# A change to a kernel

A Trainium2 kernel in Tile for eight cores. Each change is traced through the code before it is run; then its result is given, and at the end why.

## The inputs

From the reference program:

~~~python
D_MODEL = 1024
BATCH = 1
SEQ = 1024
DEPTH = 1
CONV_DIM = D_MODEL
CONV_KERNEL = 31
SSM_EXPAND = 2
SSM_DIM = SSM_EXPAND * D_MODEL
SSM_HEAD_DIM = 64
SSM_HEADS = SSM_DIM // SSM_HEAD_DIM
SSM_GROUPS = 4
SSM_STATE = 128
SSM_CONV = 4
SSM_CHUNK = 128
SSM_BC = 2 * SSM_GROUPS * SSM_STATE
FFN_DIM = 2816
FFN_CONV = 3
DN_ALPHA = (2 * DEPTH) ** 0.25
DN_BETA = (8 * DEPTH) ** -0.25
LN_EPS = 1e-5
RMS_EPS = 1e-5
IN_SIZES = (2 * CONV_DIM, SSM_DIM, SSM_DIM + SSM_BC, SSM_HEADS, D_MODEL, D_MODEL)
IN_DIM = sum(IN_SIZES)
kernel_name = "hybrid_conformer_ssd_deepnorm"
~~~

The reference program's inputs, by name, type and shape, before any split over the cores:

~~~text
x: bfloat16 [1, 1024, 1024]
ln_in_g: bfloat16 [1024]
ln_in_b: bfloat16 [1024]
w_in: bfloat16 [1, 1024, 9248]
conv_dw_w: bfloat16 [1, 31, 1024]
conv_dw_b: bfloat16 [1, 1024]
conv_ln_g: bfloat16 [1, 1024]
conv_ln_b: bfloat16 [1, 1024]
w_conv_out: bfloat16 [1, 1024, 1024]
ssm_conv_w: bfloat16 [1, 4, 3072]
ssm_conv_b: bfloat16 [1, 3072]
ssm_dt_bias: bfloat16 [1, 32]
ssm_a_log: bfloat16 [1, 32]
ssm_d: bfloat16 [1, 32]
ssm_norm_w: bfloat16 [1, 2048]
w_ssm_out: bfloat16 [1, 2048, 1024]
w_o: bfloat16 [1, 1024, 1024]
ln1_g: bfloat16 [1, 1024]
ln1_b: bfloat16 [1, 1024]
w_ffn_up: bfloat16 [1, 1024, 5632]
ffn_dw_w: bfloat16 [1, 3, 5632]
ffn_dw_b: bfloat16 [1, 5632]
w_ffn_down: bfloat16 [1, 2816, 1024]
ln2_g: bfloat16 [1, 1024]
ln2_b: bfloat16 [1, 1024]
~~~

## The kernel

This version passes the check below. Parts that the changes do not touch are left out, as marked.

~~~python
import contextlib
import concourse.bass as bass
import concourse.tile as tile
from concourse import mybir
from concourse.replica_groups import get_cc_xor_peer_info
from concourse.libnrt import PhysicalAddress, get_dma_mask_from_physical, logical_to_physical_core_id
BF = mybir.dt.bfloat16
F32 = mybir.dt.float32
ACT = mybir.ActivationFunctionType
OP = mybir.AluOpType
ALL8 = ("core_a", "core_b", "hbm")
ALPHA = 2.0 ** 0.25
EPS = 1e-5
def input_shard_spec():
    return {
        "x": (None, ALL8, None),
        "conv_dw_w": (None, None, ALL8),
        "conv_dw_b": (None, ALL8),
        "ssm_dt_bias": (None, ALL8),
        "ssm_a_log": (None, ALL8),
        "ssm_d": (None, ALL8),
    }
def kernel(tc, ins, outs):
    nc = tc.nc
    ins = {k: v[tuple([slice(None)] * len(v.shape))] for k, v in ins.items()}
    out = outs[0]
    groups = [list(range(8))]
    pid = nc.partition_id()
    es = contextlib.ExitStack()
    with es:
        cst = es.enter_context(tc.sbuf_pool(name="cst", bufs=1))
        wp = es.enter_context(tc.sbuf_pool(name="wp", bufs=1))
        big = es.enter_context(tc.sbuf_pool(name="big", bufs=1))
        wk = es.enter_context(tc.sbuf_pool(name="wk", bufs=2))
        psA = es.enter_context(tc.psum_pool(name="psA", bufs=2))
        psV = es.enter_context(tc.psum_pool(name="psV", bufs=2))
        psB = es.enter_context(tc.psum_pool(name="psB", bufs=2))
        psC = es.enter_context(tc.psum_pool(name="psC", bufs=2))
        def sync_after(ins_, tgt):
            tc.add_manual_dep(ins_.ins, tgt.ins.name,
                              mybir.DependencyInfo(mybir.DependencyClass.Sync, mybir.DependencyReason.DATA),
                              reason="order")
        def mm(*a, **k):
            return tc.keep_in_program_order(nc.tensor.matmul(*a, **k))
        keep = tc.keep_in_program_order
        def tp(*a):
            return tc.keep_in_program_order(nc.tensor.transpose(*a))
        xo = cst.tile([128, 1024], BF, name="xo")
        for q in range(2):
            (nc.sync, nc.scalar)[q].dma_start(out=xo[:, q * 512:(q + 1) * 512], in_=ins["x"][0][:, q * 512:(q + 1) * 512])
        rowL = cst.tile([16, 128], BF, name="rowL")
        for q, nm in enumerate(("ln_in_g", "ln_in_b")):
            tc.keep_in_program_order((nc.sync, nc.scalar)[q].dma_start(out=rowL[q * 8:q * 8 + 8, :], in_=ins[nm].rearrange("(k p) -> k p", p=128)))
        ones = cst.tile([128, 128], BF, name="ones")
        nc.vector.memset(ones[:], 1.0)
        ident = cst.tile([128, 128], BF, name="ident")
        pair = cst.tile([128, 128], F32, name="pair")
        nc.vector.memset(pair[:], 0.0)
        ule = cst.tile([128, 128], BF, name="ule")
        ggt = cst.tile([128, 128], BF, name="ggt")
        nc.gpsimd.affine_select(out=ident[:], in_=ones[:], pattern=[[-1, 128]], compare_op=OP.is_equal,
                                fill=0.0, base=0, channel_multiplier=1)
        nc.gpsimd.affine_select(out=ule[:], in_=ones[:], pattern=[[1, 128]], compare_op=OP.is_ge,
                                fill=0.0, base=0, channel_multiplier=-1)
        nc.gpsimd.affine_select(out=ggt[:], in_=ones[:], pattern=[[-1, 128]], compare_op=OP.is_gt,
                                fill=0.0, base=0, channel_multiplier=1)
        zer = cst.tile([128, 512], BF, name="zer")
        nc.vector.memset(zer[:], 0.0)
        mhalf = cst.tile([128, 8], F32, name="mhalf")
        nc.vector.memset(mhalf[:], -0.5)
        def rows(name, parts, width):
            return cst.tile([parts, width], BF, name=name)
        def vecs(name, src, blocks, nrow):
            v = cst.tile([128, len(blocks), nrow], F32, name=name)
            pt = psB.tile([128, len(blocks), nrow], BF, name="pt_" + name, tag="pb")
            for b, (o, m) in enumerate(blocks):
                tp(pt[:m, b, :], src[:, o:o + m], ident[:nrow, :nrow])
            if all(m == 128 for _, m in blocks):
                nc.vector.tensor_copy(v[:], pt[:])
            else:
                for b, (o, m) in enumerate(blocks):
                    nc.vector.tensor_copy(v[:m, b], pt[:m, b])
            return v
        dtb = cst.tile([128, 4], BF, name="dtb")
        alg = cst.tile([128, 4], BF, name="alg")
        tc.keep_in_program_order(nc.scalar.dma_start(out=dtb[:], in_=ins["ssm_dt_bias"][0].partition_broadcast(128)))
        tc.keep_in_program_order(nc.scalar.dma_start(out=alg[:], in_=ins["ssm_a_log"][0].partition_broadcast(128)))
        rowC = rows("rowC", 33, 128)
        nc.vector.memset(rowC[:], 0.0)
        nc.scalar.dma_start(out=rowC[0:31, :], in_=ins["conv_dw_w"][0])
        nc.scalar.dma_start(out=rowC[32:33, :], in_=ins["conv_dw_b"])
        gB = (pid // 2) * 128
        w_in = ins["w_in"][0].rearrange("(k p) c -> p k c", p=128)
        wdt = wp.tile([128, 8, 4], BF, name="wdt")
        wall = wp.tile([128, 8 * 1280], BF, name="wall", tag="slW")
        wpos = [0]
        def ldw(off, n, after=None):
            t = wall[:, wpos[0]:wpos[0] + 8 * n].rearrange("p (k c) -> p k c", k=8)
            wpos[0] += 8 * n
            d_ = nc.sync.dma_start(out=t, in_=w_in[:, :, bass.ds(off, n)])
            if after is not None:
                sync_after(d_, after)
            return t
        oBC = gB + (pid % 2) * 512
        wX = [ldw(pid * 256 + 4096, 128)]
        wBC = ldw(oBC + 6144, 128)
        rowS = rows("rowS", 5, 384)
        scw = ins["ssm_conv_w"][0]
        scb = ins["ssm_conv_b"]
        for r_, n_, v_ in ((0, 4, scw), (4, 1, scb)):
            nc.sync.dma_start(out=rowS[r_:r_ + n_, 0:256], in_=v_[:, bass.ds(pid * 256, 256)])
            nc.sync.dma_start(out=rowS[r_:r_ + n_, 256:384], in_=v_[:, bass.ds(oBC + 2048, 128)])
        nc.sync.dma_start(out=wdt[:], in_=w_in[:, :, bass.ds(pid * 4 + 7168, 4)])
        sA = big.tile([128, 24, 128], BF, name="sA", tag="xA")
        rA = big.tile([128, 24, 128], BF, name="rA", tag="xB")
        sV, sG = sA[:, 0:8], sA[:, 8:24].rearrange("p (S i) f -> p S i f", i=2)
        rV, rG = rA[:, 0:8], rA[:, 8:24].rearrange("p (S i) f -> p S i f", i=2)
        sB = big.tile([128, 8, 2, 128], BF, name="sB")
        rB = big.tile([128, 8, 2, 128], BF, name="rB")
        KORD = [(0, 4), (1, 5), (2, 6), (3, 7)]
        KPOS = {k: (pi, kk) for pi, ks in enumerate(KORD) for kk, k in enumerate(ks)}
        sT = big.tile([128, 4, 2, 128], BF, name="sT", tag="xH")
        rT = wp.tile([128, 4, 8, 2, 128], BF, name="rT", tag="slH")
        def hT(k, a, b):
            pi, kk = KPOS[k]
            return rT[:, pi, a:b, kk, :]
        def open_cc(sems, shared):
            es2 = contextlib.ExitStack()
            cc = es2.enter_context(tc.collective(replica_groups=groups, sems=sems, shared_outs=shared))
            return es2, cc
        def exchange(cc, q, dst, src, **kw):
            cc.remote_dma_broadcast_einops(dst, src, remote_sem=cc.sems[q], **kw)
            cc.wait_inc(cc.sems[q], 16, acquire=[dst])
            return cc.last_trigger
        bcT = big.tile([128, 2, 1024], BF, name="bcT", tag="slK")
        cx1, cc = open_cc(8, [rT[:], rA[:], rB[:], bcT[:]])
        mv = cst.tile([128, 3, 2], F32, name="mv")
        ve = cst.tile([128, 3], F32, name="ve")
        rstd = cst.tile([128, 3], F32, name="rstd")
        nmr = cst.tile([128, 3], F32, name="nmr")
        def ln_halves(src, i, dst, act=True):
            st = wk.tile([128, 2, 6], F32, name="bnst", bufs=4)
            for q in range(2):
                nc.vector.bn_stats(out=st[:, q], in_=src[q])
            nc.vector.bn_aggr(out=mv[:, i], in_=st[:].rearrange("p a b -> p (a b)"))
            nc.vector.tensor_scalar(ve[:, i:i + 1], mv[:, i, 1:2], EPS, None, OP.add)
            nc.gpsimd.tensor_tensor(rstd[:, i:i + 1], ve[:, i:i + 1], mhalf[:, 0:1], OP.pow)
            nc.vector.scalar_tensor_tensor(nmr[:, i:i + 1], mv[:, i, 0:1], -1.0, rstd[:, i:i + 1], OP.mult, OP.mult)
            if act:
                nc.scalar.activation(dst[:, 0:512], src[0], ACT.Identity, bias=nmr[:, i:i + 1], scale=rstd[:, i:i + 1])
            else:
                nc.vector.tensor_scalar(dst[:, 0:512], src[0], rstd[:, i:i + 1], nmr[:, i:i + 1], OP.mult, OP.add)
            nc.vector.tensor_scalar(dst[:, 512:1024], src[1], rstd[:, i:i + 1], nmr[:, i:i + 1], OP.mult, OP.add)
        def gather_T(src, dst, ring, q0, g_, b_):
            pth = [psB.tile([128, 4, 128], BF, name=f"pt_h{q}", tag="pb") for q in range(2)]
            for k in (0, 4, 1, 5, 2, 6, 3, 7):
                tp(pth[k // 4][:, k % 4], src[:, k * 128:(k + 1) * 128], ident[:])
            for pi in range(4):
                nc.scalar.activation(dst[:, pi, 0], pth[0][:, pi], ACT.Identity, bias=b_(pi), scale=g_(pi))
                nc.vector.tensor_scalar(dst[:, pi, 1], pth[1][:, pi], g_(pi + 4), b_(pi + 4), OP.mult, OP.add)
                last_ = exchange(cc, q0 + pi, ring[:, pi], dst[:, pi], repeat="R p k f -> S p R k f")
            return last_
        def busy(n):
            pw_ = psC.tile([128, 512], F32, name="pwarm", tag="pc")
            for _ in range(n):
                mm(pw_[:], ones[:], zer[:], start=True, stop=True)
        busy(8)
        xn = big.tile([128, 1024], BF, name="xn")
        vL = vecs("vL", rowL, [(0, 128)], 16)
        e32 = cst.tile([128, 32], BF, name="e32")
# ... lines 171 to 173 left out
        ln_halves([xo[:, 0:512], xo[:, 512:1024]], 0, xn, act=False)
        lastT = gather_T(xn, sT, rT, 0, lambda k: vL[:, 0, k:k + 1], lambda k: vL[:, 0, 8 + k:9 + k])
        def late(eng=None, **kw):
            sync_after((eng or nc.sync).dma_start(**kw), lastT)
        wX.append(ldw(pid * 256 + 4224, 128, lastT))
        wG = ldw(pid * 128 + 1024, 128, lastT)
        wA = ldw(pid * 128, 128, lastT)
        dsk = cst.tile([128, 4], BF, name="dsk")
        late(nc.gpsimd, out=dsk[:], in_=ins["ssm_d"][0].partition_broadcast(128))
        rowM = rows("rowM", 48, 128)
        RM = {}
        r = 0
        for nm, n in (("conv_ln_g", 8), ("conv_ln_b", 8), ("ssm_norm_w", 16), ("ln1_g", 8), ("ln1_b", 8)):
# ... lines 187 to 194 left out
        wsv = ins["w_ssm_out"][0].rearrange("(k p) c -> p k c", p=128)
        wso = [None, wp.tile([128, 8, 1024], BF, name="wso1", tag="slB")]
        wco = wp.tile([128, 8, 1024], BF, name="wco", tag="slC")
        busy(6)
        psw = psB.tile([128, 3, 2, 2], F32, name="psw", tag="pb")
        psb = psB.tile([128, 8], F32, name="psb", tag="pb")
# ... lines 201 to 209 left out
        vB = cst.tile([128, 4], F32, name="vB")
        nc.vector.tensor_copy(vB[:], psb[:, 0:4])
        e64 = cst.tile([128, 64], BF, name="e64")
        for g in range(2):
            nc.vector.tensor_copy(e64[g * 64:g * 64 + 64, :], ident[g * 64:g * 64 + 64, g * 64:g * 64 + 64])
        vSb = cst.tile([128, 12], BF, name="vSb")
        nc.vector.tensor_copy(vSb[:], psw[:].rearrange("p q j g -> p (q j g)"))
        dsw = wp.tile([128, 12, 64], BF, name="dsw")
        nc.vector.tensor_tensor(dsw[:], e64[:].unsqueeze(1).to_broadcast([128, 12, 64]),
                                vSb[:].unsqueeze(2).to_broadcast([128, 12, 64]), OP.mult)
        pcw = psB.tile([128, 4, 8], F32, name="pcw", tag="pb")
# ... lines 221 to 224 left out
        vCb = cst.tile([128, 32], BF, name="vCb")
        nc.vector.tensor_copy(vCb[:], pcw[:].rearrange("p g k -> p (g k)"))
        dcw = wp.tile([128, 32, 32], BF, name="dcw")
        nc.vector.tensor_tensor(dcw[:], e32[:].unsqueeze(1).to_broadcast([128, 32, 32]),
                                vCb[:].unsqueeze(2).to_broadcast([128, 32, 32]), OP.mult)
        def proj(w, c0, half, between=None):
            ps = psA.tile([128, 512], F32, name="ps", tag="pa")
            for k in range(8):
                mm(ps[:], w[:, k, c0:c0 + 128], hT(k, half * 4, half * 4 + 4), start=(k == 0), stop=(k == 7))
                if between is not None:
                    next(between, None)
            return ps
        def h8(ap):
            return ap.rearrange("p (a b) -> p a b", b=64)
        def hs8(half):
            return slice(half * 64, half * 64 + 64)
        rawt = big.tile([128, 3, 1028], BF, name="rawt", tag="slI")
        raw = [rawt[:, q] for q in range(3)]
        cvd = [big.tile([128, 1024], BF, name=f"cvd{q}") for q in range(4)]
# ... lines 244 to 246 left out
        RsT = wp.tile([128, 3, 2, 1026], BF, name="RsT", tag="slA")
        Rs = [RsT[:, q] for q in range(3)]
        def stack2(q):
            for g in range(2):
                for s_ in range(2):
                    d_ = (nc.sync, nc.gpsimd)[s_].dma_start(out=Rs[q][s_ * 64:s_ * 64 + 64, g, :], in_=raw[q][g * 64:g * 64 + 64, s_:s_ + 1026])
            return d_
        def stack(dst, src, n, engs):
            for g in range(4):
                for s_ in range(4):
                    engs[s_ % 2].dma_start(out=dst[s_ * 32:s_ * 32 + 32, g, 0:n], in_=src[g * 32:g * 32 + 32, s_:s_ + n])
        def evac_raw(q, half, ps, act=False):
            dst = raw[q][:, 3 + half * 512:3 + half * 512 + 512]
            if act:
                return nc.scalar.copy(dst, ps[:])
            return nc.vector.tensor_copy(dst, ps[:])
        eal = cst.tile([128, 4], F32, name="eal")
        nc.scalar.activation(eal[:], alg[:], ACT.Exp)
        psr = {}
        for q in (2, 0):
            for half in range(2):
                pool, tg = ((psV, "pv"), (psA, "pa"))[q // 2]
                psr[q, half] = pool.tile([128, 512], F32, name="psr", tag=tg)
        pdt = psB.tile([128, 8, 4], F32, name="pdt", tag="pb")
        mm(pdt[:].rearrange("p a b -> p (a b)"), ones[:], zer[:, 0:32], start=True, stop=False, skip_group_check=True)
        for pi, ks in enumerate(KORD):
            for c in range(8):
                for k in ks:
                    mm(pdt[:, c], hT(k, c, c + 1).rearrange("p a f -> p (a f)"), wdt[:, k], start=False, stop=(pi == 3 and k == ks[1]),
                       skip_group_check=True)
            for q in (2, 0):
                for half in range(2):
                    for k in ks:
                        mm(psr[q, half][:], (wBC if q == 2 else wX[0])[:, k, :], hT(k, half * 4, half * 4 + 4),
                           start=(pi == 0 and k == ks[0]), stop=(pi == 3 and k == ks[1]), skip_group_check=True)
        dtr = cst.tile([128, 8, 4], F32, name="dtr")
        dt = cst.tile([128, 8, 4], F32, name="dt")
        t1 = cst.tile([128, 8, 4], F32, name="dt_t1")
        abf = cst.tile([128, 8, 4], BF, name="abf")
        nc.vector.tensor_tensor(dtr[:], pdt[:], dtb[:].unsqueeze(1).to_broadcast([128, 8, 4]), OP.add)
        nc.vector.scalar_tensor_tensor(t1[:], dtr[:], -1.0, dtr[:], OP.mult, OP.max)
        nc.scalar.activation(t1[:], t1[:], ACT.Exp, scale=-1.0)
        nc.scalar.activation(t1[:], t1[:], ACT.Ln, bias=1.0)
        for q in (2, 0):
            for half in range(2):
                e_ = evac_raw(q, half, psr[q, half], act=(half == 1))
                if half == 0:
                    tc.keep_in_program_order(e_)
            stack2(q)
        nc.vector.scalar_tensor_tensor(dt[:], dtr[:], 0.0, t1[:], OP.max, OP.add)
        nc.vector.scalar_tensor_tensor(abf[:], dt[:], -1.0, eal[:].unsqueeze(1).to_broadcast([128, 8, 4]), OP.mult, OP.mult)
        evac_raw(1, 0, proj(wX[1], 0, 0))
        pds = psB.tile([128, 2, 32], F32, name="pds", tag="pb")
        mm(pds[:, 0], ggt[:], abf[:].rearrange("p a b -> p (a b)"), start=True, stop=True)
        mm(pds[:, 1], ones[:], abf[:].rearrange("p a b -> p (a b)"), start=True, stop=True)
        dse = cst.tile([128, 2, 32], F32, name="dse")
        nc.scalar.activation(dse[:], pds[:], ACT.Exp)
        dsx = cst.tile([128, 8, 4], F32, name="dsx")
        nc.vector.tensor_tensor(dsx[:], dt[:], dse[:, 0].rearrange("p (a b) -> p a b", b=4), OP.mult)
        EE = big.tile([128, 2, 8, 512], BF, name="EE", tag="slE")
        E, EA = EE[:, 0], EE[:, 1]
        def decays():
            for c in range(8):
                ar = wk.tile([128, 4, 128], BF, name="ar", tag="wA", bufs=4)
                nc.vector.tensor_tensor(ar[:], ule[:].unsqueeze(1).to_broadcast([128, 4, 128]),
                                        abf[:, c].unsqueeze(2).to_broadcast([128, 4, 128]), OP.mult)
                for (L, D) in ((ggt, E), (ones, EA)):
                    if c == 0 and D is EA:
                        continue
                    pe = psC.tile([128, 512], F32, name="pe", tag="pc")
                    mm(pe[:], L[:], ar[:].rearrange("p a b -> p (a b)"), start=True, stop=True)
                    nc.scalar.activation(D[:, c], pe[:], ACT.Exp)
                    yield
        def taps4(q, half):
            ps = psV.tile([128, 512], F32, name="psv", tag="pv")
            for j in range(2):
                for g in range(2):
                    mm(ps[g * 64:g * 64 + 64, :], dsw[:, q * 4 + j * 2 + g], Rs[q][:, g, half * 512 + 2 * j:half * 512 + 2 * j + 512],
                       start=(j == 0), stop=(j == 1), skip_group_check=True)
            return ps
        def conv4(q):
            for half in range(2):
                ps = taps4(q, half)
                nc.scalar.activation(cvd[q][:, half * 512:half * 512 + 512], ps[:], ACT.Silu, bias=vB[:, q:q + 1])
        bcp = big.tile([128, 1024], BF, name="bcp", tag="slN")
        def swap_bc():
            for half in range(2):
                ps = taps4(2, half)
                nc.vector.tensor_scalar(bcp[:, half * 512:half * 512 + 512], ps[:], vB[:, 2:3], None, OP.add)
            for arm in tc.SwitchCoreId([mybir.EngineType.Pool], n=256):
                pa = arm.pa
                peer = get_cc_xor_peer_info(arm.logical, 1, node_id_4=arm.node_id_4)
                slot = bcT[:, arm.logical % 2]
                me_ = get_dma_mask_from_physical(pa.phys, pa.phys)
                cc.remote_dma(slot, bcp[:], remote_sem=cc.sems[7], pid=peer.peer_pid, routing_id=peer.peer_routing_id,
                              dma_engine_mask=peer.peer_dma_mask)
                cc.remote_dma(slot, bcp[:], remote_sem=cc.sems[7], pid=pa.pnc, routing_id=pa.rid, dma_engine_mask=me_)
                cc.wait_inc(cc.sems[7], peer.peer_dma_mask.bit_count() + me_.bit_count(), acquire=[bcT[:]])
        dec = decays()
        evac_raw(1, 1, proj(wX[1], 0, 1, dec))
        stack2(1)
        swap_bc()
        pg0 = proj(wG, 0, 0, dec)
        for _ in dec:
            pass
        conv4(0)
        def zgate(j, half, between):
            pz = proj(wZ, j * 128, half, between)
            nc.scalar.activation(sB[:, :, j, hs8(half)], h8(pz[:]), ACT.Silu)
        vpad = big.tile([128, 1056], BF, name="vpad", tag="slO")
        nc.vector.memset(vpad[:, 0:30], 0.0)
        nc.vector.memset(vpad[:, 1054:1056], 0.0)
        def glu_half(half):
            pg = pg0 if half == 0 else proj(wG, 0, half)
            sg = wk.tile([128, 512], BF, name="sg", tag="wB", bufs=2)
            nc.scalar.activation(sg[:], pg[:], ACT.Tanh, scale=0.5)
            nc.vector.tensor_scalar(sg[:], sg[:], 0.5, 0.5, OP.mult, OP.add)
            yield
            pa = proj(wA, 0, half)
            nc.vector.tensor_tensor(vpad[:, 30 + half * 512:30 + half * 512 + 512], pa[:], sg[:], OP.mult)
            yield
        gl = [glu_half(0), glu_half(1)]
        next(gl[0])
        BT, CT = cvd[2], cvd[3]
        for half in range(2):
            for q in (3, 2):
                hs_ = slice(half * 512, half * 512 + 512)
                sil = tc.keep_in_program_order(nc.scalar.activation(cvd[q][:, hs_], bcT[:, q - 2, hs_], ACT.Silu))
                if half == 0 and q == 3:
                    swapped = sil
        wZ = ldw(pid * 256 + 2048, 256, swapped)
        for k, (w_, v_) in enumerate(((wso[1], wsv[:, 8:16]), (wco, ins["w_conv_out"][0].rearrange("(k p) c -> p k c", p=128)))):
            sync_after(nc.sync.dma_start(out=w_[:], in_=v_), swapped)
        next(gl[0])
        conv4(1)
        next(gl[1])
        M = E.rearrange("p c (h l) -> p c h l", l=128)
        CS = EA.rearrange("p c (h l) -> p c h l", l=128)
        for c in range(1, 8):
            nc.gpsimd.tensor_tensor(CS[:, c], CS[:, c], CT[:, c * 128:(c + 1) * 128].unsqueeze(1).to_broadcast([128, 4, 128]), OP.mult)
        Bt = big.tile([128, 8, 128], BF, name="Bt", tag="slN")
        pt = psB.tile([128, 8, 128], BF, name="pt_b", tag="pb")
# ... lines 389 to 391 left out
        cbm = big.tile([128, 8, 128], BF, name="cbm", tag="slM")
        for g in range(2):
            pc = psC.tile([128, 4, 128], F32, name="pcb", tag="pc")
            for c in range(4):
                cs = slice((g * 4 + c) * 128, (g * 4 + c + 1) * 128)
                mm(pc[:, c], BT[:, cs], CT[:, cs], start=True, stop=True)
            nc.vector.tensor_tensor(cbm[:, g * 4:g * 4 + 4], pc[:], ule[:].unsqueeze(1).to_broadcast([128, 4, 128]), OP.mult)
        next(gl[1])
        Rv = wp.tile([128, 4, 1052], BF, name="Rv", tag="slD")
        stack(Rv, vpad, 1052, (nc.sync, nc.gpsimd))
        wso[0] = wp.tile([128, 8, 1024], BF, name="wso0", tag="slA")
        nc.sync.dma_start(out=wso[0][:], in_=wsv[:, 0:8])
        def late3(**kw):
            sync_after(nc.sync.dma_start(**kw), swapped)
        wGa = ldw(pid * 128 + 7200, 128, swapped)
        wGb = ldw(pid * 128 + 8224, 128, swapped)
        hown = big.tile([128, 4, 2, 2, 64], BF, name="hown")
        for hh in range(2):
            for kk in range(2):
                late3(out=hown[:, :, kk, hh, :], in_=rT[:, :, bass.ds(pid // 2 + hh * 4, 1), kk, bass.ds((pid % 2) * 64, 64)].rearrange("p a o f -> p a (o f)"))
        bc = {}
        bcol = cst.tile([128, 4, 512], BF, name="bcol")
        for i_, nm in enumerate(("ln1_g", "ln1_b", "ln2_g", "ln2_b")):
            for n in range(2):
                late3(out=bcol[n * 64:n * 64 + 64, i_], in_=ins[nm].flatten()[n * 512:n * 512 + 512].partition_broadcast(64))
            bc[nm] = bcol[:, i_]
        for nm in ("ln1_g", "ln1_b"):
            nc.gpsimd.tensor_scalar(bc[nm], bc[nm], ALPHA, 0.0, OP.mult, OP.add)
        nc.gpsimd.tensor_scalar(hown[:], hown[:], ALPHA, 0.0, OP.mult, OP.add)
        xdt = big.tile([128, 8, 256], BF, name="xdt", tag="slJ")
        xTt = big.tile([128, 2, 16, 64], BF, name="xTt", tag="slX")
        xds = big.tile([128, 8, 256], BF, name="xds", tag="slK")
        def scale_x(eng, D_, src, w_, c4):
            eng.tensor_tensor(D_[:, c4 * 4:c4 * 4 + 4].rearrange("p c (h q) -> p (c h) q", q=64), src,
                              w_[:, c4 * 4:c4 * 4 + 4].rearrange("p c h -> p (c h)").unsqueeze(2).to_broadcast([128, 16, 64]), OP.mult)
        for c4 in range(2):
            pt = psB.tile([128, 4, 256], BF, name="pt_xx", tag="pb")
            for c in range(4):
                for j in range(2):
                    cc_ = (c4 * 4 + c) * 128
                    tp(pt[:, c, j * 128:(j + 1) * 128], cvd[j][:, cc_:cc_ + 128], ident[:])
            px = pt[:].rearrange("p c (h q) -> p (c h) q", q=64)
            scale_x(nc.vector, xds, px, dsx, c4)
            nc.scalar.copy(xTt[:, c4], px)
            scale_x(nc.gpsimd, xdt, xTt[:, c4], dt, c4)
        S = big.tile([128, 8, 256], BF, name="S", tag="slL")
        def chain():
            for c in range(7):
                ps = psC.tile([128, 256], F32, name="pst", tag="pc")
                mm(ps[:], Bt[:, c], xds[:, c], start=True, stop=True)
                if c == 0:
                    nc.vector.tensor_copy(S[:, 1], ps[:])
                else:
                    for h in range(4):
                        hs = slice(h * 64, h * 64 + 64)
                        nc.vector.scalar_tensor_tensor(S[:, c + 1, hs], S[:, c, hs], dse[:, 1, c * 4 + h:c * 4 + h + 1], ps[:, hs], OP.mult, OP.add)
                for c_ in ((0, 1) if c == 0 else (c + 1,)):
                    keep(nc.vector.tensor_tensor(M[:, c_], M[:, c_], cbm[:, c_].unsqueeze(1).to_broadcast([128, 4, 128]), OP.mult))
                if c > 0:
                    yield
                    yield
                    yield
                    yield
        ch = chain()
        for j in range(2):
            for half in range(2):
                zgate(j, half, ch)
        for _ in ch:
            pass
        ddk = wp.tile([128, 2, 128], BF, name="ddk")
        dskf = cst.tile([128, 2], F32, name="dskf")
        for hh in range(2):
            nc.vector.tensor_copy(dskf[hh * 64:hh * 64 + 64, :], dsk[hh * 64:hh * 64 + 64, :].rearrange("p (j h) -> p j h", h=2)[:, :, hh])
        for j in range(2):
            nc.vector.tensor_scalar(ddk[:, j], ident[:], dskf[:, j:j + 1], None, OP.mult)
        for c4 in range(2):
            for j in range(2):
                py = psC.tile([128, 512], F32, name="py", tag="pc")
                mm(py[:], ddk[:, j], cvd[j][:, c4 * 512:c4 * 512 + 512], start=True, stop=False, skip_group_check=True)
                for c in range(4):
                    ci = c4 * 4 + c
                    for (L_, D_) in ((xdt, M), (S, CS)):
                        if ci == 0 and L_ is S:
                            continue
                        for hh in range(2):
                            h = j * 2 + hh
                            mm(py[hh * 64:hh * 64 + 64, c * 128:(c + 1) * 128], L_[:, ci, h * 64:h * 64 + 64], D_[:, ci, h],
                               start=False, stop=(ci == 0 or L_ is S), skip_group_check=True)
                nc.vector.tensor_tensor(sB[:, :, j, hs8(c4)], h8(py[:]), sB[:, :, j, hs8(c4)], OP.mult)
        exchange(cc, 4, rB[:], sB[:], rearrange="R p S i f -> S p R i f")
        vM = vecs("vM", rowM, [(0, 128)], 48)
        vF = vecs("vF", rowF, [(0, 128), (128, 128), (256, 96), (352, 128), (480, 128), (608, 96)], 4)
        def VM(nm, k):
            return vM[:, 0, RM[nm] + k:RM[nm] + k + 1]
        pcv = [psV.tile([128, 512], F32, name="psc", tag="pv") for _ in range(2)]
        for half in range(2):
            for st_ in range(8):
                for g in range(4):
                    mm(pcv[half][g * 32:g * 32 + 32, :], dcw[:, g * 8 + st_],
                       Rv[:, g, half * 512 + 4 * st_:half * 512 + 4 * st_ + 512],
                       start=(st_ == 0), stop=(st_ == 7), skip_group_check=True)
            dst = sV[:, :, hs8(half)]
            if half == 0:
                nc.scalar.activation(dst, h8(pcv[half][:]), ACT.Identity, bias=vB[:, 3:4])
            else:
                nc.vector.tensor_scalar(dst, h8(pcv[half][:]), vB[:, 3:4], None, OP.add)
        exchange(cc, 5, rV, sV, rearrange="R p S f -> S p R f")
        def rows_of(ps_, n, scl, nm):
            vv = cst.tile([128, n], F32, name="vv_" + nm)
            rs_ = cst.tile([128, n], F32, name="rs_" + nm)
            nc.vector.tensor_scalar(vv[:], ps_[:], scl, EPS, OP.mult, OP.add)
            tc.keep_in_program_order(nc.gpsimd.tensor_tensor(rs_[:], vv[:], mhalf[:, 0:n], OP.pow))
            dg = wk.tile([128, n, 128], BF, name="dg_" + nm, bufs=1)
            for g in range(n):
                nc.vector.tensor_scalar(dg[:, g], ident[:], rs_[:, g:g + 1], None, OP.mult)
            pq = psB.tile([128, n, 128], F32, name="pq_" + nm, tag="pb")
            mm(pq[:].rearrange("p a b -> p (a b)"), ones[:], dg[:].rearrange("p a b -> p (a b)"), start=True, stop=True)
            rb = wk.tile([128, n, 128], BF, name="rb_" + nm, bufs=1)
            nc.vector.tensor_copy(rb[:], pq[:])
            return rb
        def gate(gi, w, half):
            pg = proj(w, 0, half)
            nc.scalar.activation(sG[:, :, gi, hs8(half)], h8(pg[:]), ACT.Tanh, scale=0.5)
        yqn = big.tile([128, 2, 2048], BF, name="yqn", tag="slI")
# ... lines 516 to 518 left out
        pr = psB.tile([128, 4], F32, name="prr", tag="pb")
        for g in range(4):
            nc.vector.tensor_tensor(yq[:, g], yr[:, g], yr[:, g], OP.mult)
        gate(0, wGa, 0)
        for g in range(4):
            for q in range(4):
                mm(pr[:, g:g + 1], yq[:, g, q * 128:(q + 1) * 128], ones[:, 0:1], start=(q == 0), stop=(q == 3))
        gate(0, wGa, 1)
        rr = rows_of(pr, 4, 1.0 / 512, "rr")
        def norm_y(g):
            for q in range(4):
                nc.vector.scalar_tensor_tensor(yn[:, g, q * 128:q * 128 + 128], yr[:, g, q * 128:q * 128 + 128],
                                               VM("ssm_norm_w", g * 4 + q), rr[:, g], OP.mult, OP.mult)
        norm_y(2)
        gate(1, wGb, 0)
        cvt = wp.tile([128, 4, 8, 128], BF, name="cvt", tag="slD")
        dv, dq, vs, t1m = [cvt[:, q] for q in range(4)]
        pm = psB.tile([128, 128], F32, name="pm", tag="pb")
        for R in range(8):
            mm(pm[:], ones[:], rV[:, R], start=(R == 0), stop=(R == 7))
        mu = wk.tile([128, 128], BF, name="mu")
        nc.vector.tensor_scalar(mu[:], pm[:], 1.0 / 1024, None, OP.mult)
        nc.vector.tensor_tensor(dv, rV, mu[:].unsqueeze(1).to_broadcast([128, 8, 128]), OP.subtract)
        nc.vector.tensor_tensor(dq, dv, dv, OP.mult)
        gate(1, wGb, 1)
        sentA = exchange(cc, 6, rG, sG, rearrange="R p S i f -> S p R i f")
        norm_y(3)
        pbs = [psA.tile([128, 4, 128], F32, name=f"pyb{q}", tag="pa") for q in range(2)]
        for q in range(2):
            mm(pbs[q][:].rearrange("p a b -> p (a b)"), ones[:], zer[:], start=True, stop=False, skip_group_check=True)
        def ssm_out(g):
            for m in range(8):
                for q in range(4):
                    k = g * 4 + q
                    mm(pbs[m // 4][:, m % 4], wso[k // 8][:, k % 8, m * 128:(m + 1) * 128], yn[:, g, q * 128:(q + 1) * 128],
                       start=False, stop=(k == 7), skip_group_check=True)
        ssm_out(2)
        pv = psB.tile([128, 1], F32, name="pvv", tag="pb")
        for R in range(8):
# ... lines 558 to 560 left out
        crs = rows_of(pv, 1, 1.0 / 1024, "cr")
        nc.vector.tensor_tensor(dv, dv, crs[:].to_broadcast([128, 8, 128]), OP.mult)
        norm_y(1)
        for R in range(8):
            nc.scalar.activation(vs[:, R], dv[:, R], ACT.Silu, bias=VM("conv_ln_b", R), scale=VM("conv_ln_g", R))
        ssm_out(0)
        ssm_out(1)
        nc.vector.tensor_scalar(rG, rG, 0.5, 0.5, OP.mult, OP.add)
        cx1.close()
        wo = wp.tile([128, 8, 1024], BF, name="wo", tag="slH")
        d = nc.sync.dma_start(out=wo[:], in_=ins["w_o"][0].rearrange("(k p) c -> p k c", p=128))
        sync_after(d, sentA)
        wup = wp.tile([128, 8, 2, 352], BF, name="wup", tag="slW")
        wuv = ins["w_ffn_up"][0].rearrange("(k p) c -> p k c", p=128)
        for q in range(2):
            d = nc.sync.dma_start(out=wup[:, :, q, :], in_=wuv[:, :, bass.ds(pid * 352 + q * 2816, 352)])
            sync_after(d, sentA)
        mix = big.tile([128, 8, 128], BF, name="mix", tag="slM")
        for q in range(2):
            nc.vector.tensor_tensor(t1m[:, q * 4:q * 4 + 4], pbs[q][:], rG[:, q * 4:q * 4 + 4, 1, :], OP.mult)
        for q in range(2):
            pa = psV.tile([128, 4, 128], F32, name="pya", tag="pv")
            for m in range(4):
                for R in range(8):
                    mm(pa[:, m], wco[:, R, (q * 4 + m) * 128:(q * 4 + m + 1) * 128], vs[:, R], start=(R == 0), stop=(R == 7))
            t2 = wk.tile([128, 4, 128], BF, name="t2m", tag="wB", bufs=2)
            nc.vector.tensor_tensor(t2[:], pa[:], rG[:, q * 4:q * 4 + 4, 0, :], OP.mult)
            nc.vector.tensor_tensor(mix[:, q * 4:q * 4 + 4], t2[:], t1m[:, q * 4:q * 4 + 4], OP.add)
        wdv = ins["w_ffn_down"][0].rearrange("(R q) c -> q R c", q=352)
        MJ = [128, 128, 96]
        wdn = []
        def ldwdn(j, after):
            t = wp.tile([128, 8, 1024], BF, name=f"wdn{j}", tag="sl" + "BAC"[j])
            d_ = nc.sync.dma_start(out=t[:MJ[j]], in_=wdv[j * 128:j * 128 + MJ[j]])
            if after is not None:
                sync_after(d_, after)
            wdn.append(t)
        ldwdn(0, sentA)
        for a_ in range(2):
            for b_ in range(2):
                nc.vector.tensor_scalar(pair[a_ * 64:a_ * 64 + 64, b_ * 64:b_ * 64 + 64], ident[a_ * 64:a_ * 64 + 64, a_ * 64:a_ * 64 + 64],
                                        0.5, None, OP.mult)
        sH = big.tile([128, 2, 4, 2, 64], BF, name="sH", tag="xH")
        rH = big.tile([128, 2, 2, 8, 4, 64], BF, name="rH", tag="slE")
        sFt = big.tile([128, 2, 3, 8, 64], BF, name="sFt", tag="xA")
        rFt = big.tile([128, 2, 3, 8, 64], BF, name="rFt", tag="xB")
        nc.vector.memset(sFt[96:128, 0, 2], 0.0)
        cx2, cc = open_cc(7, [rH[:], rFt[:]])
        epsc = cst.tile([128, 3], F32, name="epsc")
        nc.vector.memset(epsc[:], 0.0)
        nc.vector.memset(epsc[:, 1:2], EPS)
        def ln_stat(ps):
            st = wk.tile([128, 6], F32, name="bnst", bufs=4)
            s2 = wk.tile([128, 3], F32, name="s2", bufs=4)
            keep(nc.vector.bn_stats(out=st[:], in_=ps[:]))
            keep(nc.vector.bn_aggr(out=s2[:, 0:2], in_=st[:]))
            keep(nc.vector.scalar_tensor_tensor(s2[:, 1:2], s2[:, 0:1], s2[:, 0:1], s2[:, 1:2], OP.mult, OP.add))
            keep(nc.vector.tensor_scalar(s2[:, 2:3], s2[:, 0:1], -1.0, None, OP.mult))
            return s2
        def ln_rstd(s2):
            p2 = psV.tile([128, 3], F32, name="p2", tag="pv")
            mm(p2[:], pair[:], epsc[:], start=True, stop=False)
            mm(p2[:], pair[:], s2[:], start=False, stop=True)
            q2 = wk.tile([128, 5], F32, name="q2", bufs=4)
            keep(nc.vector.tensor_copy(q2[:, 0:3], p2[:]))
            nc.vector.scalar_tensor_tensor(q2[:, 3:4], q2[:, 0:1], q2[:, 2:3], q2[:, 1:2], OP.mult, OP.add)
            tc.keep_in_program_order(nc.gpsimd.tensor_tensor(q2[:, 4:5], q2[:, 3:4], mhalf[:, 0:1], OP.pow))
            return q2[:, 0:1], q2[:, 4:5]
        def w_out(h):
            ps = psA.tile([128, 512], F32, name="pwo", tag="pa")
            mm(ps[:], ones[:], zer[:], start=True, stop=False, skip_group_check=True)
            for pi in range(4):
                for n in range(2):
                    mm(ps[n * 64:n * 64 + 64, pi * 128:pi * 128 + 128], hown[:, pi, n, h, :], ident[:], start=False, stop=False, skip_group_check=True)
            yield ps
            for c in range(8):
                for n in range(2):
                    mm(ps[n * 64:n * 64 + 64, :], mix[:, c, hs8(h)], wo[:, c, n * 512:(n + 1) * 512], start=False, stop=(c == 7), skip_group_check=True)
                yield ps
        h1n = big.tile([128, 2, 512], BF, name="h1n", tag="slN")
        h1a = big.tile([128, 2, 512], BF, name="h1a", tag="slK")
        def spread(h):
            pts = [psB.tile([128, 2, 2, 64], BF, name=f"pt_h1{q}", tag="pb") for q in range(2)]
# ... lines 644 to 650 left out
                    nc.vector.tensor_scalar(sH[:, h, f, n], pts[1][:, pp, n], VM("ln1_g", f + 4 * n), VM("ln1_b", f + 4 * n), OP.mult, OP.add)
# ... lines 652 to 654 left out
        def residual(h):
            tc.keep_in_program_order(nc.vector.tensor_tensor(h1a[:, h], h1n[:, h], bc["ln1_g"], OP.mult))
            nc.vector.tensor_tensor(h1a[:, h], h1a[:, h], bc["ln1_b"], OP.add)
# ... lines 658 to 661 left out
        for _ in range(6):
            pw1 = next(w1)
        m0, r0 = ln_rstd(st0)
        for _ in w1:
# ... lines 666 to 679 left out
        ub = big.tile([128, 4, 516], BF, name="ub", tag="slI")
        ut = cst.tile([128, 6, 2], BF, name="ut")
        nc.vector.memset(ut[:], 0.0)
        un = [0]
        def up(h, j):
# ... lines 685 to 687 left out
            for s in range(2):
# ... lines 689 to 691 left out
                uu.append((u, pool.tile([128, 512], F32, name="pu", tag=tg)))
            def up_mm(s, pp):
                for kk in range(4):
                    k = 2 * pp + kk // 2 + 4 * (kk % 2)
                    mm(uu[s][1][:m], wup[:, k, s, j * 128:j * 128 + m], rH[:, h, pp, :, kk, :], start=(pp == 0 and kk == 0), stop=(pp == 1 and kk == 3))
            for s, pp in (((0, 0), (1, 0), (0, 1), (1, 1)) if j == 0 and h == 0 else ((0, 0), (0, 1), (1, 0), (1, 1))):
                up_mm(s, pp)
            for s in range(2):
# ... lines 700 to 705 left out
                a = wk.tile([128, 512], BF, name=f"cva{s}", tag="wA", bufs=4)
                b = wk.tile([128, 512], BF, name="cvb", tag="wC", bufs=2)
                b2 = wk.tile([128, 512], BF, name="cvc", tag="wC2", bufs=2)
# ... lines 709 to 714 left out
            ag = wk.tile([128, 512], BF, name="ag", tag="wB", bufs=2)
            keep(nc.scalar.activation(ag[:m], cv[0][:m], ACT.Silu))
            keep(nc.vector.tensor_tensor(sFt[:m, h, j], h8(ag[:m]), h8(cv[1][:m]), OP.mult))
        def sendF(q, h, j0, j1, m):
            exchange(cc, q, rFt[:m, h, j0:j1], sFt[:m, h, j0:j1], rearrange="R p j S f -> S p j R f")
# ... lines 720 to 728 left out
        o1 = big.tile([128, 2, 512], BF, name="o1", tag="slO")
        sO = big.tile([128, 2, 512], BF, name="sO", tag="xH")
        rO = wp.tile([128, 2, 8, 512], BF, name="rO", tag="slH")
        cx3, cc = open_cc(3, [rO[:]])
        ov = out[0].rearrange("(h R t) (n f) -> h n t R f", h=2, t=64, n=2)
        def down(h):
            ps = psA.tile([128, 512], F32, name="pd", tag="pa")
            mm(ps[:], ident[:], h1a[:, h], start=True, stop=False, skip_group_check=True)
            for j in range(3):
                m = MJ[j]
                for R in range(8):
                    for n in range(2):
                        mm(ps[n * 64:n * 64 + 64, :], rFt[:m, h, j, R], wdn[j][:m, R, n * 512:(n + 1) * 512],
                           start=False, stop=(j == 2 and R == 7), skip_group_check=True)
                    yield ps
        def finish_half(h, ps, st, parts):
            m_, r_ = ln_rstd(st)
            keep(nc.vector.scalar_tensor_tensor(o1[:, h], ps[:], m_, bc["ln2_g"], OP.subtract, OP.mult))
            ET = mybir.EngineType
# ... lines 748 to 750 left out
                keep(nc.vector.scalar_tensor_tensor(sO[:, h, c], o1[:, h, c], r_, bc["ln2_b"][:, c], OP.mult, OP.add))
            for arm in tc.SwitchCoreId([ET.Pool, ET.SP, ET.Activation], n=256):
# ... lines 753 to 761 left out
                else:
                    if h == 0:
                        cc.wait_entry_barrier(synchronizes=[rO[:]])
                    for n in range(2):
                        (nc.sync if n == 0 else nc.scalar).dma_start(out=ov[h, n, :, 0], in_=sO[n * 64:n * 64 + 64, h])
                    for q, c in enumerate(cols):
                        cc.wait_inc(cc.sems[h + q], sum(m.bit_count() for m in masks[1:]), acquire=[rO[:, h, 1:, c]])
                        for n in range(2):
                            (nc.sync if n == 0 else nc.scalar).dma_start(out=ov[h, n, :, 1:, c], in_=rO[n * 64:n * 64 + 64, h, 1:, c])
# ... lines 771 to 774 left out
        for _ in range(5):
# ... lines 776 to 782 left out
~~~

## The check

Each version is built for the chip and then run in the instruction-level simulator with its race detector on. The run must end, and the outputs must be finite and agree with the reference within bounds. A version can fail by a data race, a semaphore race, a deadlock, NaN or inf, wrong values, a read of memory that it has not written, or a refusal by the build. The simulator fills memory that was never written with NaN and refuses most reads of bytes that still belong to an earlier tile. Tile gives a tile its slot at its first write; tiles of one tag take their slots in the order in which the code first writes them, while other ready work may be reordered; a deadlock over slots is found when the kernel is built.

## Change 1, to the kernel above

~~~diff
--- before.py
+++ after.py
@@ -40,8 +40,10 @@
             tc.add_manual_dep(ins_.ins, tgt.ins.name,
                               mybir.DependencyInfo(mybir.DependencyClass.Sync, mybir.DependencyReason.DATA),
                               reason="order")
+        lastmm = [None]
         def mm(*a, **k):
-            return tc.keep_in_program_order(nc.tensor.matmul(*a, **k))
+            lastmm[0] = tc.keep_in_program_order(nc.tensor.matmul(*a, **k))
+            return lastmm[0]
         keep = tc.keep_in_program_order
         def tp(*a):
             return tc.keep_in_program_order(nc.tensor.transpose(*a))
@@ -104,13 +106,13 @@
         oBC = gB + (pid % 2) * 512
         wX = [ldw(pid * 256 + 4096, 128)]
         wBC = ldw(oBC + 6144, 128)
+        nc.sync.dma_start(out=wdt[:], in_=w_in[:, :, bass.ds(pid * 4 + 7168, 4)])
         rowS = rows("rowS", 5, 384)
         scw = ins["ssm_conv_w"][0]
         scb = ins["ssm_conv_b"]
         for r_, n_, v_ in ((0, 4, scw), (4, 1, scb)):
             nc.sync.dma_start(out=rowS[r_:r_ + n_, 0:256], in_=v_[:, bass.ds(pid * 256, 256)])
             nc.sync.dma_start(out=rowS[r_:r_ + n_, 256:384], in_=v_[:, bass.ds(oBC + 2048, 128)])
-        nc.sync.dma_start(out=wdt[:], in_=w_in[:, :, bass.ds(pid * 4 + 7168, 4)])
         sA = big.tile([128, 24, 128], BF, name="sA", tag="xA")
         rA = big.tile([128, 24, 128], BF, name="rA", tag="xB")
         sV, sG = sA[:, 0:8], sA[:, 8:24].rearrange("p (S i) f -> p S i f", i=2)
@@ -327,7 +329,10 @@
         def conv4(q):
             for half in range(2):
                 ps = taps4(q, half)
+                if half == 0:
+                    first = lastmm[0]
                 nc.scalar.activation(cvd[q][:, half * 512:half * 512 + 512], ps[:], ACT.Silu, bias=vB[:, q:q + 1])
+            return first
         bcp = big.tile([128, 1024], BF, name="bcp", tag="slN")
         def swap_bc():
             for half in range(2):
@@ -349,7 +354,7 @@
         pg0 = proj(wG, 0, 0, dec)
         for _ in dec:
             pass
-        conv4(0)
+        swapped = conv4(0)
         def zgate(j, half, between):
             pz = proj(wZ, j * 128, half, between)
             nc.scalar.activation(sB[:, :, j, hs8(half)], h8(pz[:]), ACT.Silu)
@@ -363,7 +368,9 @@
             nc.vector.tensor_scalar(sg[:], sg[:], 0.5, 0.5, OP.mult, OP.add)
             yield
             pa = proj(wA, 0, half)
-            nc.vector.tensor_tensor(vpad[:, 30 + half * 512:30 + half * 512 + 512], pa[:], sg[:], OP.mult)
+            if half == 1:
+                yield
+            keep(nc.vector.tensor_tensor(vpad[:, 30 + half * 512:30 + half * 512 + 512], pa[:], sg[:], OP.mult))
             yield
         gl = [glu_half(0), glu_half(1)]
         next(gl[0])
@@ -371,12 +378,11 @@
         for half in range(2):
             for q in (3, 2):
                 hs_ = slice(half * 512, half * 512 + 512)
-                sil = tc.keep_in_program_order(nc.scalar.activation(cvd[q][:, hs_], bcT[:, q - 2, hs_], ACT.Silu))
-                if half == 0 and q == 3:
-                    swapped = sil
+                tc.keep_in_program_order(nc.scalar.activation(cvd[q][:, hs_], bcT[:, q - 2, hs_], ACT.Silu))
         wZ = ldw(pid * 256 + 2048, 256, swapped)
-        for k, (w_, v_) in enumerate(((wso[1], wsv[:, 8:16]), (wco, ins["w_conv_out"][0].rearrange("(k p) c -> p k c", p=128)))):
-            sync_after(nc.sync.dma_start(out=w_[:], in_=v_), swapped)
+        wGa = ldw(pid * 128 + 7200, 128, swapped)
+        wGb = ldw(pid * 128 + 8224, 128, swapped)
+        sync_after(nc.sync.dma_start(out=wso[1][:], in_=wsv[:, 8:16]), swapped)
         next(gl[0])
         conv4(1)
         next(gl[1])
@@ -397,33 +403,14 @@
                 mm(pc[:, c], BT[:, cs], CT[:, cs], start=True, stop=True)
             nc.vector.tensor_tensor(cbm[:, g * 4:g * 4 + 4], pc[:], ule[:].unsqueeze(1).to_broadcast([128, 4, 128]), OP.mult)
         next(gl[1])
-        Rv = wp.tile([128, 4, 1052], BF, name="Rv", tag="slD")
-        stack(Rv, vpad, 1052, (nc.sync, nc.gpsimd))
         wso[0] = wp.tile([128, 8, 1024], BF, name="wso0", tag="slA")
         nc.sync.dma_start(out=wso[0][:], in_=wsv[:, 0:8])
-        def late3(**kw):
-            sync_after(nc.sync.dma_start(**kw), swapped)
-        wGa = ldw(pid * 128 + 7200, 128, swapped)
-        wGb = ldw(pid * 128 + 8224, 128, swapped)
-        hown = big.tile([128, 4, 2, 2, 64], BF, name="hown")
-        for hh in range(2):
-            for kk in range(2):
-                late3(out=hown[:, :, kk, hh, :], in_=rT[:, :, bass.ds(pid // 2 + hh * 4, 1), kk, bass.ds((pid % 2) * 64, 64)].rearrange("p a o f -> p a (o f)"))
-        bc = {}
-        bcol = cst.tile([128, 4, 512], BF, name="bcol")
-        for i_, nm in enumerate(("ln1_g", "ln1_b", "ln2_g", "ln2_b")):
-            for n in range(2):
-                late3(out=bcol[n * 64:n * 64 + 64, i_], in_=ins[nm].flatten()[n * 512:n * 512 + 512].partition_broadcast(64))
-            bc[nm] = bcol[:, i_]
-        for nm in ("ln1_g", "ln1_b"):
-            nc.gpsimd.tensor_scalar(bc[nm], bc[nm], ALPHA, 0.0, OP.mult, OP.add)
-        nc.gpsimd.tensor_scalar(hown[:], hown[:], ALPHA, 0.0, OP.mult, OP.add)
         xdt = big.tile([128, 8, 256], BF, name="xdt", tag="slJ")
         xTt = big.tile([128, 2, 16, 64], BF, name="xTt", tag="slX")
         xds = big.tile([128, 8, 256], BF, name="xds", tag="slK")
         def scale_x(eng, D_, src, w_, c4):
-            eng.tensor_tensor(D_[:, c4 * 4:c4 * 4 + 4].rearrange("p c (h q) -> p (c h) q", q=64), src,
-                              w_[:, c4 * 4:c4 * 4 + 4].rearrange("p c h -> p (c h)").unsqueeze(2).to_broadcast([128, 16, 64]), OP.mult)
+            keep(eng.tensor_tensor(D_[:, c4 * 4:c4 * 4 + 4].rearrange("p c (h q) -> p (c h) q", q=64), src,
+                              w_[:, c4 * 4:c4 * 4 + 4].rearrange("p c h -> p (c h)").unsqueeze(2).to_broadcast([128, 16, 64]), OP.mult))
         for c4 in range(2):
             pt = psB.tile([128, 4, 256], BF, name="pt_xx", tag="pb")
             for c in range(4):
@@ -432,10 +419,16 @@
                     tp(pt[:, c, j * 128:(j + 1) * 128], cvd[j][:, cc_:cc_ + 128], ident[:])
             px = pt[:].rearrange("p c (h q) -> p (c h) q", q=64)
             scale_x(nc.vector, xds, px, dsx, c4)
+            if c4 == 0:
+                next(gl[1])
             nc.scalar.copy(xTt[:, c4], px)
             scale_x(nc.gpsimd, xdt, xTt[:, c4], dt, c4)
+        Rv = wp.tile([128, 4, 1052], BF, name="Rv", tag="slD")
+        stack(Rv, vpad, 1052, (nc.sync, nc.gpsimd))
         S = big.tile([128, 8, 256], BF, name="S", tag="slL")
         def chain():
+            for _ in range(3):
+                yield
             for c in range(7):
                 ps = psC.tile([128, 256], F32, name="pst", tag="pc")
                 mm(ps[:], Bt[:, c], xds[:, c], start=True, stop=True)
@@ -495,7 +488,22 @@
                 nc.scalar.activation(dst, h8(pcv[half][:]), ACT.Identity, bias=vB[:, 3:4])
             else:
                 nc.vector.tensor_scalar(dst, h8(pcv[half][:]), vB[:, 3:4], None, OP.add)
-        exchange(cc, 5, rV, sV, rearrange="R p S f -> S p R f")
+        sentV = exchange(cc, 5, rV, sV, rearrange="R p S f -> S p R f")
+        sync_after(nc.sync.dma_start(out=wco[:], in_=ins["w_conv_out"][0].rearrange("(k p) c -> p k c", p=128)), sentV)
+        def late3(**kw):
+            sync_after(nc.sync.dma_start(**kw), sentV)
+        hown = big.tile([128, 4, 2, 2, 64], BF, name="hown")
+        for hh in range(2):
+            for kk in range(2):
+                late3(out=hown[:, :, kk, hh, :], in_=rT[:, :, bass.ds(pid // 2 + hh * 4, 1), kk, bass.ds((pid % 2) * 64, 64)].rearrange("p a o f -> p a (o f)"))
+        bc = {}
+        bcol = cst.tile([128, 4, 512], BF, name="bcol")
+        for i_, nm in enumerate(("ln1_g", "ln1_b", "ln2_g", "ln2_b")):
+            for n in range(2):
+                late3(out=bcol[n * 64:n * 64 + 64, i_], in_=ins[nm].flatten()[n * 512:n * 512 + 512].partition_broadcast(64))
+            bc[nm] = bcol[:, i_]
+        for nm in ("ln1_g", "ln1_b"):
+            nc.gpsimd.tensor_scalar(bc[nm], bc[nm], ALPHA, 0.0, OP.mult, OP.add)
         def rows_of(ps_, n, scl, nm):
             vv = cst.tile([128, n], F32, name="vv_" + nm)
             rs_ = cst.tile([128, n], F32, name="rs_" + nm)
@@ -542,6 +550,7 @@
         nc.vector.tensor_tensor(dq, dv, dv, OP.mult)
         gate(1, wGb, 1)
         sentA = exchange(cc, 6, rG, sG, rearrange="R p S i f -> S p R i f")
+        nc.gpsimd.tensor_scalar(hown[:], hown[:], ALPHA, 0.0, OP.mult, OP.add)
         norm_y(3)
         pbs = [psA.tile([128, 4, 128], F32, name=f"pyb{q}", tag="pa") for q in range(2)]
         for q in range(2):
~~~

### Trace

1. Hunks in order.
 - `lastmm` / `mm`: records the latest matmul handle.
 - `wdt` load: moved ahead of the `rowS` loads on the sync queue.
 - `conv4`: returns the last tap matmul of half 0; `swapped = conv4(0)` replaces the silu handle.
 - `glu_half`: one more `yield` when half is 1; the `vpad` write becomes kept.
 - Loads: `wGa`, `wGb` move up beside `wZ` (tile `wall`); `wso[1]` (slB) stays; `wco` (slC) leaves.
 - `Rv` (slD) and its `stack` move after the transpose loop; `hown`, `bcol`, `late3` and the `bc` scaling leave.
 - `scale_x` is kept; `next(gl[1])` is added at c4 = 0.
 - `chain` gains three leading yields.
 - After exchange 5: `sentV`, `wco`, `late3`, `hown`, `bcol` and the `bc` scaling on gpsimd.
 - After exchange 6: the `hown` scaling.

2. Does `lastmm[0]` hold a usable handle? `mm` stores what `tc.keep_in_program_order(nc.tensor.matmul(...))` returns. The old `swapped` was also a return value of `keep_in_program_order`, and `sync_after` took its `tgt.ins.name`, so the wrapper returns the instruction. `conv4` reads `lastmm[0]` straight after `taps4(q, 0)`, whose last `mm` is j = 1, g = 1. `first` is bound at half 0 before `return first`. The name is sound, and `swapped` is bound before its first printed use, `wZ = ldw(..., swapped)`.

3. Does the earlier trigger expose memory? After `swapped` come `wZ`, `wGa`, `wGb` and `wso[1]`. The visible `wall` cursor per k runs wX0 0, wBC 128, wX1 256, wG 384, wA 512, wZ 640 to 896, wGa to 1024, wGb to 1152, out of 1280. The order of `ldw` calls among wZ, wGa, wGb is as before, so the columns are too. The ranges are disjoint and nothing has read them. `wso[1]` writes its own tile; the printed later tenant of slB is `wdn0`. None of these destinations is a remote-write target, so the old wait on the swap protected none of their bytes.

4. Can the new target deadlock the sync queue? The target matmul reads `Rs[0]`, filled by `stack2(0)`, and `dsw`, both earlier in the code. `stack2(1)` and `swap_bc` are also issued before `conv4(0)`. No load behind `swapped` feeds the target: taps4(0, 0) needs neither wZ nor wso1. The dependency graph has no back edge here.

5. `glu_half` counts. For gl[0]: first `next` reaches the `sg` yield, the second computes `pa` and writes `vpad[30:542]`, then yields. For gl[1]: the `next` after `conv4(1)` yields after `sg`; the `next` after `cbm` runs `proj(wA, 0, 1)` and stops at the new yield; the one at c4 = 0 writes `vpad[542:1054]`. There is no fourth call and none is needed. Is `vpad` complete before `stack(Rv, vpad, ...)`? The memsets fill 0:30 and 1054:1056, both halves are written, and the stack now follows the c4 loop. It reads up to column s_ + 1052 = 1055. Every byte is written under that name first.

6. PSUM for the postponed read: `pa` of half 1 sits in psA with two slots. The next psA requests are the `pz` tiles of `zgate`, which come after the c4 loop. The first `pz` takes the slot of `pg`, freed by its Tanh; the second takes that of `pa`, freed by the `vpad` multiply. That multiply does not depend on any `pz`. No cycle over slots.

7. Kept vector order: xds(c4 = 0), vpad half 1, xds(c4 = 1). xds(c4 = 0) waits for transposes of `cvd[0]`, `cvd[1]`, and for slK to be released by `bcT`, whose readers are the four silu operations before it. The c4 = 1 transposes need a psB slot; of two slots, the older tile `pt_b` must be evacuated, which feeds `Bt` and needs nothing from here (lines 389 to 391 are left out). vpad half 1 needs only a matmul already issued and `sg`. On gpsimd, xdt(0) then xdt(1) read `xTt`, written by `nc.scalar.copy`. GpSimd touches SBUF only, and the Trainium skill's PSUM page bars it from PSUM, so `px` goes to vector and scalar alone. Nothing circular.

8. `Rv` against the load now in front of it: `wso[0]` takes slA from `RsT`, so its DMA waits for the taps of q = 0, 1, 2, all earlier. None of them reads `Rv`. `Rv` is first written before `cvt` in slD, and the `pcv` matmuls read it later. A different issue order of the two DMAs does not matter, since their bytes differ.

9. `chain` counts: 3 leading yields, none for c = 0, four each for c = 1..6, giving 27. Four `zgate` calls make 32 `next(between, None)` steps. The generator therefore finishes inside the fourth projection, and `for _ in ch` sweeps any rest. At c = 0 it multiplies M[0] and M[1]; at c = 3 M[4]; at c = 6 M[7]. S[1] to S[7] are written, and the output loop skips S at ci = 0. Values are unchanged.

10. `sentV`: `exchange` returns `cc.last_trigger`, the kind already used for `lastT` and `sentA`. The trigger waits for `sV`, hence `pcv`, `Rv` and `vpad`; none depends on `wco`, `hown` or `bcol`. `wco` is first read by the `pa[:, m]` matmuls after `cx1.close()`. Its tag mate `wdn2` is written later. Read-after-write is a visible tile dependency.

11. Does `hown` still read valid `rT` bytes? `rT[:, pi]` was acquired in `gather_T` by `wait_inc(cc.sems[q], 16, acquire=[dst])` for q = 0..3. No printed later write goes to `rT`. The next tenant of slH is `wo`, written after `cx1.close()`, and it must wait for release by the `hown` loads and by the gates' `hT` reads. The DMA page warns that two DMAs on one queue are not ordered; here the ordering is the tile release across slH, not the shared queue. The order holds.

12. The scalings: `bc[nm]` for ln1 is scaled after its `late3` loads and read in `residual`, later. The ln2 rows stay unscaled, as before. `hown` is scaled once on gpsimd after exchange 6, before `w_out` reads it on TensorE. Could Pool stall for ever on the `bc` scaling? It waits for DMAs whose gate, `sentV`, precedes it; those DMAs finish on their own. The stall is finite.

13. Late names: `late3` and `bc` have no printed use between the old and new positions, and no omitted lines lie between those positions. `wdt` is loaded earlier, whole, before the `pdt` matmuls. Space does not grow: the same tiles and tags remain. Semaphore numbers 4, 5, 6 and 7 keep their counts.

14. Weighing: no printed line yields a fault. The riskiest access is the late `hown` read of `rT`, because slH is handed to `wo` afterwards; the tile release that `wo`'s first write must wait for closes it. Next is the split `vpad` write, closed by the third `next(gl[1])` before `stack`. Residual doubt is an unseen slot or scheduling effect. The forecast is that it passes.

Verdict before the run: it passes the check (chance of passing: 86 in 100).

### Result

The version passed the check.

## Why change 1 passed

A near version read memory that it had not written, or went out of bounds:

~~~text
concourse.bass_interp.WorkerFailure: Worker process crashed during simulation: 1 (exit code 1), 2 (exit code 1), 3 (exit code 1), 4 (exit code 1), 5 (exit code 1), 6 (exit code 1), 7 (exit code 1), 8 (exit code 1)
Worker 1 raised RuntimeError: Attempt to read data for sbuf tensor vpad_1342 (id: 70) accessed memory that's partially uninitialized
(The other workers' errors are in this exception's `raised`, and on stderr.)
~~~

From that version to this one:

~~~diff
--- before.py
+++ after.py
@@ -406,6 +406,4 @@
         wso[0] = wp.tile([128, 8, 1024], BF, name="wso0", tag="slA")
         nc.sync.dma_start(out=wso[0][:], in_=wsv[:, 0:8])
-        Rv = wp.tile([128, 4, 1052], BF, name="Rv", tag="slD")
-        stack(Rv, vpad, 1052, (nc.sync, nc.gpsimd))
         xdt = big.tile([128, 8, 256], BF, name="xdt", tag="slJ")
         xTt = big.tile([128, 2, 16, 64], BF, name="xTt", tag="slX")
@@ -426,4 +424,6 @@
             nc.scalar.copy(xTt[:, c4], px)
             scale_x(nc.gpsimd, xdt, xTt[:, c4], dt, c4)
+        Rv = wp.tile([128, 4, 1052], BF, name="Rv", tag="slD")
+        stack(Rv, vpad, 1052, (nc.sync, nc.gpsimd))
         S = big.tile([128, 8, 256], BF, name="S", tag="slL")
         def chain():
~~~

The place most easily broken is the read of `vpad` by `stack(Rv, vpad, 1052, ...)`. Change 1 gives `glu_half` an extra `yield` when `half == 1`, so the multiply that fills `vpad[:, 542:1054]` is now issued by the third `next(gl[1])`, inside the c4 loop at `c4 == 0`. The second one, after `cbm`, stops just short of it.

Tile tracks dependencies from accesses as the code issues them, so a read issued before a write cannot wait for it. In the near version `Rv` and its `stack` stood before the c4 loop. At that point only columns 0:542 and 1054:1056 had been written, while the stack reads columns 0 to 1054. The message fits: `vpad_1342` "accessed memory that's partially uninitialized". It names the read tensor; that columns 542 to 1053 were the missing ones follows from the code.

The passing version issues `stack` after the loop, hence after the third `next`, and the tile dependency then orders the DMA behind the multiply. The kernel before change 1 was safe with `stack` in the early place because the second `next(gl[1])` already did the write. The deciding rule comes from the code and Tile's tracking of accesses in issue order; the message confirms it.

On a chip. No chip run of this version is shown, and a pass in the simulator leaves that open.

The trace in hindsight. The forecast was right. Step 5 decided it: it counted three `next(gl[1])` calls and placed `stack` after the third. Step 14 ranked the `rT` read first and this `vpad` split second; the near run shows that the split was where a small move fails.

One detail of step 5 is false: "It reads up to column s_ + 1052 = 1055". With s_ = 3 the slice is 3:1055, so the last column read is 1054. The memset of 1054:1056 covers it either way.

Recounted, step 9's 27 yields against 32 calls and step 3's `wall` columns stand. The pass settles, for the simulator, the slot doubts of steps 6 and 7 and the trigger doubt of step 4. Step 7 noted that lines 389 to 391 are left out.

To carry over. When a generator gains a `yield` before a write, recount which `next` call now issues that write, and check that every reader of the buffer, here the `stack` DMAs on `vpad`, is issued after that call.
